# A change to a kernel

A Trainium2 kernel in Tile. Each change is traced through the code before it is run; then its result is given, and at the end why.

## The inputs

From the reference program:

~~~python
D_MODEL = 1024
BATCH = 1
SEQ = 1024
DEPTH = 1
D_MIX = D_MODEL
D_POOL = D_MIX // 2
POOL_WINDOWS = (2, 4, 8, 16)
N_POOL_GROUPS = len(POOL_WINDOWS)
POOL_GROUP = D_POOL // N_POOL_GROUPS
HEAD_DIM = 64
D_ATTN = D_MIX - D_POOL
N_HEADS = D_ATTN // HEAD_DIM
N_KV_HEADS = 2
GQA_GROUP = N_HEADS // N_KV_HEADS
D_KV = N_KV_HEADS * HEAD_DIM
WINDOW = 128
BLOCK = 128
IN_WIDTHS = (D_POOL, D_POOL, D_ATTN, D_KV, D_KV, D_ATTN)
D_IN = sum(IN_WIDTHS)
EPS = 1e-6
NEG_INF = -1e30
CHUNK = 64
Q_BLOCK = 128
H_FOX = 8
H_CHK = 8
W_FOX = H_FOX * HEAD_DIM
W_CHK = H_CHK * HEAD_DIM
LEFT_CHUNKS = 8
MAX_REL = 128
N_REL = 2 * MAX_REL + 1
N_BRANCH = 2
D_FF = 4 * D_MODEL
NEG = -1e30
N_IN = 3 * W_FOX + H_FOX + 3 * W_CHK + N_BRANCH * D_MODEL
SPLITS = tuple(np.cumsum([W_FOX, W_FOX, W_FOX, H_FOX, W_CHK, W_CHK, W_CHK]).tolist())
_drawn_inputs = setup_inputs
def setup_inputs(seed=0):
    out = dict(first_inputs(seed))
    for name, value in second_inputs(seed + 1).items():
        if name != "x":
            out[name + "_2"] = value
    return out
def setup_inputs(seed=0):
    import zlib
    import numpy as np
    out = dict(_drawn_inputs(seed))
    spreads = {}
    factors = {'attn_sinks': 5.432,
     'norm1_2': 8.0,
     'rel_bias_2': 3.264,
     'norm2_2': 3.597,
     'final_norm_2': 2.673}
    for name, (base, spread) in spreads.items():
        noise = np.random.default_rng([zlib.crc32(name.encode()), seed]).standard_normal(out[name].shape)
        drawn = base * np.exp(spread * noise) if base else spread * noise
        out[name] = __import__('jax').numpy.asarray(drawn.astype(out[name].dtype))
    for name, factor in factors.items():
        out[name] = (out[name] * factor).astype(out[name].dtype)
    return out
~~~

## The kernel

This version passes the check below. Parts that the changes do not touch are left out, as marked.

~~~python
import heapq
import math
from collections import deque
from contextlib import ExitStack
import concourse.bass as bass
import concourse.tile as tile
from concourse import mybir
from concourse.masks import make_identity
from concourse._compat import with_exitstack
F32 = mybir.dt.float32
F32R = mybir.dt.float32r
I32 = mybir.dt.int32
AF = mybir.ActivationFunctionType
ALU = mybir.AluOpType
PSUM = bass.MemoryType.PSUM
S = 1024
D = 1024
KT = 8
NEG = -1e30
EPS = 1e-6
NU = 95
class Emit:
    def __init__(self, ctx, tc, a):
        self.tc, self.nc, self.a = tc, tc.nc, a
        pool = lambda n, b, **kw: ctx.enter_context(tc.tile_pool(name=n, bufs=b, **kw))
        self.cp = pool("const", 1)
# ... lines 27 to 36 stand in the diff
        self.pending = {}
    def at(self, dt, fn, tag=None):
        self.seq += 1
        heapq.heappush(self.heap, (self.t + dt, self.seq, fn, tag))
        if tag is not None:
            self.pending[tag] = (self.t + dt, self.seq)
    def _pop(self):
        _, q, fn, tag = heapq.heappop(self.heap)
        if tag is not None and self.pending.get(tag, (0, 0))[1] == q:
            del self.pending[tag]
        fn()
    def need(self, tag):
        while tag in self.pending:
            self._pop()
    def flush(self):
        while self.heap:
            self._pop()
    def pe(self, ns):
        self.t += ns
        while self.heap and self.heap[0][0] <= self.t:
            self._pop()
    def u(self, dt=F32, name="u"):
        return self.up.tile([128, 512], dt, name=name, tag="u")
    def row(self, name="r"):
        return self.sp.tile([128, 1040], F32, name=name, tag="r")
    def stat(self, n=4, name="st"):
        return self.st.tile([128, 8], F32, name=name, tag="st")
    def mmt(self):
        return self.mmp.tile([128, 512], F32, name="mm", tag="mm")
    def mm(self, out, lhsT, rhs, start, stop):
# ... lines 67 to 72 left out
    def hi(self, out, in_):
        self.nc.scalar.copy(out, in_)
    def lo(self, out, in0, hi, eng=None):
        (eng or self.nc.vector).tensor_tensor(out=out, in0=in0, in1=hi.bitcast(F32), op=ALU.subtract)
    def rstd(self, ss, n=1):
        p = self.nc.gpsimd
        y = self.stat(name="ry")[:, 0:n]
        p.tensor_scalar(out=y, in0=ss, scalar1=1.0 / D, scalar2=EPS, op0=ALU.mult, op1=ALU.add)
        p.tensor_tensor(out=y, in0=y, in1=self.mhalf[:, 0:n], op=ALU.pow)
        return y
class Weights:
# ... lines 84 to 87 left out
    def add(self, name, halves):
        self.index[name] = len(self.specs)
        self.specs.append((name, halves))
    def _dma(self):
        i = self.n_dma
        self.n_dma += 1
        tiles = []
        for src, k in self.specs[i][1]:
            r = self.e.u(name="wr")
            self.e.nc.sync.dma_start(out=r.rearrange("p (k f) -> p k f", k=k), in_=src)
            tiles.append(r)
        self.raw[i] = tiles
    def want(self, i_split, i_dma):
        n = len(self.specs)
        while self.n_dma <= min(max(i_dma, i_split), n - 1):
            self._dma()
        while self.n_split <= min(i_split, n - 1):
# ... lines 105 to 107 left out
            for r in self.raw.pop(i):
# ... lines 109 to 111 left out
                out.append((h, l))
            self.parts[self.specs[i][0]] = out
    def get(self, name, ahead=None):
        i = self.index[name]
        a = self.ahead_split if ahead is None else ahead
        self.want(i + a, i + max(a, self.ahead_dma))
        return self.parts[name]
    def pop(self, name):
        return self.parts.pop(name)
class Filler:
    def __init__(self, items):
        self.items = deque(items)
        self.done = set()
        self.cur = None
    def step(self):
        while True:
            if self.cur is None:
                if not self.items:
                    return None
                key, fn = self.items.popleft()
                self.cur = (key, fn())
            try:
                return next(self.cur[1])
# ... lines 135 to 140 stand in the diff
            if d is None:
                return
            ns -= d
    def ensure(self, keys):
        for k in keys:
            while k not in self.done:
                if self.step() is None:
                    assert k in self.done, k
        self.pump(0)
def run(gen):
    for _ in gen:
        pass
class Group:
    def __init__(self, e, kind, h, G, needs=()):
        self.e, self.kind, self.h, self.G, self.needs = e, kind, h, G, needs
        self.qs = list(range(4 * G, 4 * G + 4))
        back = {"swa": 1, "fox": 7, "chk": 4}[kind]
        self.k0 = {i: max(0, i - back) for i in self.qs}
        cols = {}
        for i in self.qs:
            for kb in range(self.k0[i], i + 1):
                cols.setdefault(kb, []).append(i)
        if kind == "chk" and G == 1:
            self.kbs = [3, 4, 2, 5, 1, 6, 0, 7]
        else:
# ... lines 166 to 171 stand in the diff
def block_kernel(ctx: ExitStack, tc: tile.TileContext, a: dict):
    e = Emit(ctx, tc, a)
    nc = e.nc
    W = Weights(e)
    ctx.enter_context(tc.manual_schedule())
    V, ACT, POOL, SY = nc.vector, nc.scalar, nc.gpsimd, nc.sync
    x_d, out_d = a["x"][0], a["out"][0]
    w_in, w_in2 = a["w_in"][0], a["w_in_2"][0]
# ... lines 180 to 186 left out
    W.add("k", colunit(w_in, 1536))
    W.add("v", colunit(w_in, 1664))
    W.add("q0", colunit(w_in, 1024))
    for p in range(4):
        W.add(f"ag{p}", colunit(w_in, 1792 + 128 * p))
        if p < 3:
            W.add(f"q{p + 1}", colunit(w_in, 1024 + 128 * (p + 1)))
        W.add(f"u{p}", colunit(w_in, 128 * p))
        W.add(f"pg{p}", colunit(w_in, 512 + 128 * p))
    for ch in range(2):
        for j in range(4):
            W.add(f"wo{ch}{j}", [rowhalf(a["w_out"][0], kt, ch) for kt in (2 * j, 2 * j + 1)])
    W.add("va0", colunit(w_in2, 1024, 256))
    W.add("ka0", colunit(w_in2, 512))
    W.add("qa0", colunit(w_in2, 0))
    fill2 = []
    for p in range(8):
        nm, c = ("a", 0) if p < 4 else ("c", 1544)
        pn, cn = ("a", 0) if p + 1 < 4 else ("c", 1544)
        if p + 1 < 8:
            fill2 += [(f"k{pn}{(p + 1) % 4}", cn + 512 + 128 * ((p + 1) % 4), "k"),
                      (f"q{pn}{(p + 1) % 4}", cn + 128 * ((p + 1) % 4), "q")]
        if p == 1:
            fill2.append(("va1", 1024 + 256, "v"))
        if p == 3:
            fill2.insert(len(fill2) - 2, ("vc0", 1544 + 1024, "v"))
        if p == 5:
            fill2.append(("vc1", 1544 + 1024 + 256, "v"))
        for j in range(2):
            fill2.append((f"g{2 * p + j}", 3080 + 128 * (2 * p + j), "g"))
    for name, c, kind in fill2:
        W.add(name, colunit(w_in2, c, 256 if kind == "v" else 128))
    for j in range(8):
        wa, wb = a["w_branch_a_2"][0], a["w_branch_b_2"][0]
        W.add(f"ab{j}", [(w[:, j * 128:(j + 1) * 128].rearrange("(k p) f -> p k f", p=128), 4) for w in (wa, wb)])
    for ch in range(2):
        for j in range(4):
            W.add(f"wp{ch}{j}", [rowhalf(a["w_out_2"][0], kt, ch) for kt in (2 * j, 2 * j + 1)])
    for c in range(8):
        for f in range(4):
            W.add(f"up{c}{f}", colunit(w_up, c * 512 + f * 128))
        for f in range(4):
            W.add(f"dn{c}{f}", [rowhalf(w_down, 4 * c + f, ch) for ch in range(2)])
    cp = e.cp
    xrows = []
    def load_x(t, eng):
        r = e.row("x")
        eng.dma_start(out=r[:, 0:D], in_=x_d[t * 128:(t + 1) * 128, :])
        return r
    xr = {t: load_x(t, SY if t % 2 == 0 else ACT) for t in range(4)}
    W.want(-1, 1)
    gains = cp.tile([128, 3, 8], F32, name="gains")
    for i, n in enumerate(("norm_pre", "norm1_2", "norm2_2")):
# ... lines 240 to 249 left out
    POOL.memset(e.mhalf, -0.5)
    zr = cp.tile([128, 128], F32R, name="zr")
    POOL.memset(zr.bitcast(F32), 0.0)
    def load_consts():
        SY.dma_start(out=sinks, in_=a["attn_sinks"].to_broadcast([128, 8]))
        SY.dma_start(out=dist, in_=a["c_dist"])
        SY.dma_start(out=ratio, in_=a["c_ratio"])
        SY.dma_start(out=pscale, in_=a["pool_scale"][0].rearrange("(k p) -> p k", p=128))
        SY.dma_start(out=fb, in_=a["forget_bias_2"].rearrange("o h -> h o"))
        V.tensor_scalar(out=pscale, in0=pscale, scalar1=0.5, scalar2=None, op0=ALU.mult)
        V.tensor_scalar(out=nsinks, in0=sinks, scalar1=-1.0, scalar2=None, op0=ALU.mult)
    def sumsq(src, acc):
        j = e.ssp.tile([128, 1024], F32, name="junk", tag="S")
        n = src.shape[-1]
        ACT.activation(j[:, 0:n], src, AF.Square, accum_out=acc)
    hT = {}
    def transpose_half(half, xs, gi, key):
        for k in range(KT):
            ps = e.tp.tile([128, 512], F32, name="tp", tag="T")
            for j in range(4):
                e.tr(ps[:, j * 128:(j + 1) * 128], xs[4 * half + j][:, k * 128:(k + 1) * 128], ident)
# ... lines 271 to 274 left out
            def f(ps=ps, h=h, l=l, g=g):
                V.scalar_tensor_tensor(out=l, in0=ps, scalar=g, in1=h.bitcast(F32), op0=ALU.mult, op1=ALU.subtract)
            e.at(500, f, (key, half, k))
            yield 436.0
# ... lines 279 to 282 left out
    def g_T(name, half, key, evac, pop=False, ahead=None):
        parts = W.get(name, ahead)
        ps = e.mmt()
        for k in range(KT):
            wh, wl = parts[k // 4]
            c = slice((k % 4) * 128, (k % 4) * 128 + 128)
            e.need((key, half, k))
            h, l = hT[key, half, k]
            e.mm(ps, wh[:, c], h, k == 0, False)
            e.mm(ps, wh[:, c], l, False, False)
            e.mm(ps, wl[:, c], h, False, k == KT - 1)
            yield 650.0
# ... lines 295 to 297 left out
    def unit(name, key, evac):
        yield from g_T(name, 0, key, evac)
        yield from g_T(name, 1, key, evac, pop=True)
# ... lines 301 to 308 left out
    def split(src, key=None, dt=0.0, store=None, eng=None):
# ... lines 310 to 329 left out
    def k_evac2(kind, p):
        def evac(ps, half):
            kl = e.u(F32R, "kl")
            for j in range(2):
# ... lines 334 to 339 left out
                def f(kh=kh, r=r, j=j):
                    o = slice(64 * (1 - j), 64 * (1 - j) + 64)
                    ACT.copy(kh[o], ps[r])
                    V.tensor_tensor(out=kl[r], in0=ps[r], in1=kh[r].bitcast(F32), op=ALU.subtract)
                e.at(600 + 400 * j, f, ("k", kind, h, half))
        return evac
    def k_evac1(ps, half):
        for j in range(2):
# ... lines 348 to 351 left out
            ACT.copy(kh[0:64], ps[r])
            def f(kh=kh, kl=kl, r=r, j=j):
                ACT.copy(kh[64:128], ps[r])
                V.tensor_tensor(out=kl[0:64], in0=ps[r], in1=kh[0:64].bitcast(F32), op=ALU.subtract)
            e.at(600 + 400 * j, f, ("k", "swa", j, half))
    vT = {}
    def v_evac1(ps, half):
        t = e.u(name="vT")
        ACT.copy(t, ps)
        vT[half] = t
    def v_finish1(half):
        ps = e.tp.tile([128, 512], F32, name="tp", tag="T")
# ... lines 364 to 366 left out
        for j in range(2):
            v = e.u(F32R, "v")
            vv = v.rearrange("p (a d) -> p a d", d=128)
            src = ps[:, j * 256:(j + 1) * 256].rearrange("p (a d) -> p a d", d=64)
            ACT.copy(vv[:, :, 0:64], src)
            def f(vv=vv, src=src):
                V.tensor_tensor(out=vv[:, :, 64:128], in0=src, in1=vv[:, :, 0:64].bitcast(F32), op=ALU.subtract)
            e.at(500, f, ("v", "swa", half))
# ... lines 375 to 377 left out
        yield 436.0
    def g_V(kind, g, t, last):
        name = f"v{kind[0] if kind == 'chk' else 'a'}{g}"
        parts = W.get(name)
        half, c = t // 4, slice((t % 4) * 128, (t % 4) * 128 + 128)
        ps = e.mmt()
        for k in range(KT):
            wh, wl = parts[k // 2]
            cc = slice((k % 2) * 256, (k % 2) * 256 + 256)
            e.need(("h1", half, k))
            h, l = hT["h1", half, k]
            e.mm(ps[:, 0:256], h[:, c], wh[:, cc], k == 0, False)
            e.mm(ps[:, 0:256], h[:, c], wl[:, cc], False, False)
            e.mm(ps[:, 0:256], l[:, c], wh[:, cc], False, k == KT - 1)
            yield 327.0
# ... lines 393 to 396 left out
        src = ps[:, 0:256].rearrange("p (a d) -> p a d", d=64)
        ACT.copy(vv[:, :, 0:64], src)
        def f():
            V.tensor_tensor(out=vv[:, :, 64:128], in0=src, in1=vv[:, :, 0:64].bitcast(F32), op=ALU.subtract)
        e.at(600, f, ("v", kind, g, t))
        for j in range(4):
            Vt[kind, 4 * g + j, t] = v[:, j * 128:(j + 1) * 128]
    def unit_V(kind, g):
        for t in range(8):
            yield from g_V(kind, g, t, t == 7)
    cb, cT = {}, [None]
    def fox_D(g, i):
        h, w = g.h, (i + 1) * 128
        if (h not in cb):
            cb[h] = [e.u(name="cb") for _ in range(2)]
            for j in range(2):
                SY.dma_start(out=cb[h][j], in_=a["c_d"][h:h + 1, j * 512:(j + 1) * 512].to_broadcast([128, 512]))
        d = e.u(name="sb") if g.G == 0 else e.row("sb")
# ... lines 415 to 418 left out
        POOL.affine_select(out=d[:, w - 128:w], in_=d[:, w - 128:w], pattern=[[-1, 128]], compare_op=ALU.is_ge,
# ... lines 420 to 423 left out
    def att_A(g, j):
        kind, h, i = g.kind, g.h, g.qs[j]
# ... lines 426 to 431 left out
        ps = e.ssp.tile([128, 1024], F32, name="S", tag="S")
        e.need(("q", kind, h, i // 4))
# ... lines 434 to 436 left out
        for half in range(2):
# ... lines 438 to 440 left out
            e.need(("k", kind, hk, half))
            c = slice(lo - 512 * half, hi - 512 * half)
            e.mm(ps[:, lo:hi], q, KH[kind, hk, half][:, c], True, False)
            e.mm(ps[:, lo:hi], q[rows], KL[kind, hk, half][:, c], False, True)
# ... lines 445 to 451 left out
        else:
            d = e.row("sb") if w > 512 else e.u(name="sb")
# ... lines 454 to 459 left out
        def f1():
            V.tensor_tensor_reduce(out=d[:, 0:w], in0=ps[:, k0:k1], in1=b, op0=ALU.add, op1=ALU.min,
                                   scale=sc, scalar=3e38, accum_out=nm)
            if kind == "swa":
                V.tensor_tensor(out=nm, in0=nm, in1=nsinks[:, h:h + 1], op=ALU.min)
        def f2():
            ACT.activation(d[:, 0:w], d[:, 0:w], AF.Exp, bias=nm, scale=-1.0, accum_out=g.sm[:, j:j + 1])
            if kind == "swa":
                ACT.activation(g.rc[:, 4 + j:5 + j], nm, AF.Exp, bias=sinks[:, h:h + 1], scale=1.0)
        def f3():
            s = g.sm[:, j:j + 1]
            if kind == "swa":
# ... lines 472 to 484 stand in the diff
        e.need(("pt", kind, h, g.G, kb))
        if n == 0:
            g.O = e.op.tile([128, 512], F32, name="O", tag="O")
            if kind == "swa":
                e.mm(g.O, zr, KH["swa", 0, 0], True, False)
        hk, vk = (h // 4, ("v", "swa", kb // 4)) if kind == "swa" else (h, ("v", kind, h // 4, kb))
        e.need(vk)
        v = Vt[kind, hk, kb]
        last = n == g.nb - 1
        e.mm(g.O[:, c], v, pth[:, c], n == 0 and kind != "swa", False)
        e.mm(g.O[:, c], v, ptl[:, c], False, last)
        if last:
            o_done(g)
    def att_B(g, n, lag=2):
        kb = g.kbs[n]
        kind, h = g.kind, g.h
        qs = g.cols[kb]
        ps = e.tp.tile([128, 512], F32, name="tp", tag="T")
        for i in qs:
            e.need(("p", kind, h, i))
            o = (kb - g.k0[i]) * 128
            e.tr(ps[:, (i % 4) * 128:(i % 4) * 128 + 128], g.sb[i][:, o:o + 128], ident)
        c = slice((qs[0] % 4) * 128, (qs[-1] % 4) * 128 + 128)
# ... lines 508 to 513 stand in the diff
        if n == g.nb - 1:
            g.sb.clear()
    def o_done(g):
        kind, h, G = g.kind, g.h, g.G
        p, j = h // 2, h % 2
        if (kind, p, G) not in OT:
            OT[kind, p, G] = e.u(name="oT")
        dst = OT[kind, p, G]
        tmp = e.u(name="otmp")
        O = g.O
        def f1():
            ACT.copy(tmp[0:64], O[64:128])
        def f2():
            V.tensor_tensor(out=dst[64 * j:64 * j + 64], in0=O[0:64], in1=tmp[0:64], op=ALU.add)
            if j == 1:
# ... lines 529 to 534 stand in the diff
            na = 4 if g else 0
            nb = prev.nb if prev else 0
# ... lines 537 to 543 stand in the diff
                    order.append(("B", ib))
# ... lines 545 to 567 stand in the diff
        ss = e.stat(name="ss")
        for j, t in enumerate(ts):
            xt = xr[t][:, 0:D]
            if j % 2 == 0:
                sumsq(xt, ss[:, j:j + 1])
            else:
                jn = e.ssp.tile([128, 1024], F32, name="junk", tag="S") if False else e.row("junk")[:, 0:D]
                V.scalar_tensor_tensor(out=jn, in0=xt, scalar=1.0, in1=xt, op0=ALU.mult, op1=ALU.mult,
                                       accum_out=ss[:, j:j + 1])
        r = e.rstd(ss[:, 0:len(ts)], len(ts))
        for j, t in enumerate(ts):
            xt = xr[t][:, 0:D]
            if j % 2 == 0:
                V.tensor_scalar(out=xt, in0=xt, scalar1=r[:, j:j + 1], scalar2=None, op0=ALU.mult)
            else:
                ACT.activation(xt, xt, AF.Copy, scale=r[:, j:j + 1])
    prep_x(range(4))
    W.want(0, 2)
    for t in (4, 5):
        xr[t] = load_x(t, SY)
    load_consts()
    run(transpose_half(0, xr, 0, "h0"))
    for t in (6, 7):
        xr[t] = load_x(t, SY)
    qsc = [[2.0 ** (2 * p + j - 2) for j in range(2)] for p in range(4)]
    run(g_T("k", 0, "h0", k_evac1))
    prep_x(range(4, 8))
    run(transpose_half(1, xr, 0, "h0"))
    run(g_T("v", 0, "h0", v_evac1))
    run(g_T("q0", 0, "h0", q_evac("swa", 0, qsc[0], False)))
    run(g_T("k", 1, "h0", k_evac1, pop=True))
    run(v_finish1(0))
    run(g_T("v", 1, "h0", v_evac1, pop=True))
    run(g_T("q0", 1, "h0", q_evac("swa", 0, qsc[0], False), pop=True))
    run(v_finish1(1))
    pw = {}
    def load_pw():
        r = e.u(name="wr")
        SY.dma_start(out=r.rearrange("p (g f) -> p g f", g=4), in_=a["pool_w"][0].rearrange("g p f -> p g f"))
        h, l = e.u(F32R, "pwh"), e.u(F32R, "pwl")
        e.at(3000, lambda: (e.hi(h, r), e.lo(l, r, h, POOL)), "pw")
        pw["h"], pw["l"] = h, l
    load_pw()
    yT, sg_a, sg_p, pooled = {}, {p: {} for p in range(4)}, {p: {} for p in range(4)}, {}
    ut = {}
    def u_evac(g):
        def evac(ps, half):
            if half == 0:
                ut[g] = e.row("u")
                POOL.memset(ut[g][:, 0:16], 0.0)
            ACT.copy(ut[g][:, 16 + 512 * half:528 + 512 * half], ps)
            if half == 1:
                e.at(800, lambda: pool_sums(g), ("pool", g))
        return evac
    def pool_sums(g):
        src = ut.pop(g)
        cur, w, n = src, 2 << g, 1
        while n < w:
            nxt = e.row("s")
            a0 = 2 * n - 1
            V.tensor_tensor(out=nxt[:, a0:1040], in0=cur[:, a0:1040], in1=cur[:, a0 - n:1040 - n], op=ALU.add)
            cur = nxt
            n *= 2
        V.tensor_tensor(out=cur[:, 16:32], in0=cur[:, 16:32], in1=ratio[:, 16 * g:16 * g + 16], op=ALU.mult)
        V.scalar_tensor_tensor(out=cur[:, 16:1040], in0=cur[:, 16:1040], scalar=1.0 / w, in1=src[:, 16:1040],
                               op0=ALU.mult, op1=ALU.subtract)
        for half in range(2):
            pooled[g, half] = split(cur[:, 16 + 512 * half:528 + 512 * half], ("pl", g, half), 0.0, eng=POOL)
    def pool_out(g):
        e.need("pw")
        e.need(("pool", g))
        for half in range(2):
            e.need(("pl", g, half))
# ... lines 641 to 643 left out
            e.mm(ps, pw["h"][:, c], ph, True, False)
            e.mm(ps, pw["h"][:, c], pl, False, False)
            e.mm(ps, pw["l"][:, c], ph, False, True)
            yield 650.0
            e.need((f"pg{g}", half))
            sg = sg_p[g].pop(half)
            y = e.u(name="y")
            def f(ps=ps, sg=sg, y=y):
                V.scalar_tensor_tensor(out=y, in0=ps, scalar=pscale[:, g:g + 1], in1=sg, op0=ALU.mult, op1=ALU.mult)
            e.at(50, f)
            yT[g, half] = split(y, ("y", g, half), 700.0, eng=POOL)
    def pair_done(kind, p, G):
        o = OT.pop((kind, p, G))
        if kind == "swa":
            e.need((f"ag{p}", G))
            sg = sg_a[p].pop(G)
            V.scalar_tensor_tensor(out=o, in0=o, scalar=0.5, in1=sg, op0=ALU.mult, op1=ALU.mult)
            yT[4 + p, G] = split(o, ("y", 4 + p, G), 600.0)
            if G == 1:
# ... lines 663 to 665 left out
        else:
            pair_done2(kind, p, G, o)
    items = []
    for p in range(4):
        items.append((f"ag{p}", lambda p=p: unit(f"ag{p}", "h0", silu_evac(sg_a[p], f"ag{p}"))))
        if p < 3:
            items.append((f"q{p + 1}", lambda p=p: unit(f"q{p + 1}", "h0", q_evac("swa", p + 1, qsc[p + 1], False))))
        items.append((f"u{p}", lambda p=p: unit(f"u{p}", "h0", u_evac(p))))
        items.append((f"pg{p}", lambda p=p: unit(f"pg{p}", "h0", silu_evac(sg_p[p], f"pg{p}"))))
        if p > 0:
            items.append((f"po{p - 1}", lambda p=p: pool_out(p - 1)))
    groups = [Group(e, "swa", 2 * p + j, G, (f"q{p}",) if p and j == 0 and G == 0 else ())
              for p in range(4) for j in range(2) for G in range(2)]
    for g in groups:
        if g.h % 2 == 1:
# ... lines 681 to 687 stand in the diff
    e.flush()
    KH.clear(), KL.clear(), Vt.clear(), pts.clear()
    run(pool_out(3))
    drop_h("h0")
    def n_group(ps, lhs, half, t, wparts, kts, ch=None):
        c = slice((t % 4) * 128, (t % 4) * 128 + 128)
        n = len(kts)
        for i, k in enumerate(kts):
            h, l = lhs[k, half]
            wh, wl = wparts[k]
            e.mm(ps, h[:, c], wh, i == 0, False)
            e.mm(ps, h[:, c], wl, False, False)
            e.mm(ps, l[:, c], wh, False, i == n - 1)
            yield 650.0
    gpost = e.row("gp")
    SY.dma_start(out=gpost[:, 0:D], in_=a["norm_post"].to_broadcast([128, D]))
    y0, ssy = {}, {}
    wo_order = [4, 5, 6, 0, 1, 2, 7, 3]
    def out1(ch):
        wp = {}
        for j in range(4):
            parts = W.get(f"wo{ch}{j}", 3 - j)
            wp[2 * j], wp[2 * j + 1] = parts
            W.pop(f"wo{ch}{j}")
        base = W.index[f"wo{ch}3"]
        for t in range(8):
            if ch == 0:
                W.want(base + min(4, (t + 1) // 2 + 0), base + 6)
            else:
                W.want(base + min(3, t // 2), base + min(4, t // 2 + 1))
            for k in wo_order:
                e.need(("y", k, t // 4))
# ... lines 720 to 726 stand in the diff
            ssy[t] = e.stat(name="ssy")
            ACT.copy(y0[t], ps)
            e.at(600, lambda: sumsq(y0[t], ssy[t][:, 0:1]))
            return
# ... lines 731 to 754 stand in the diff
                V.tensor_scalar(out=xs[:, 512 * j:512 * j + 512], in0=xt[j], scalar1=r, scalar2=None, op0=ALU.mult)
# ... lines 756 to 775 stand in the diff
                e.need((tagk, t))
            yield from transpose_half(half, src, gi, key)
# ... lines 778 to 785 stand in the diff
        SY.dma_start(out=r[:, 0:64].rearrange("p (k f) -> p k f", k=8),
                     in_=w_in2[:, 1536:1544].rearrange("(k p) f -> p k f", p=128))
        ws = [e.u(F32R, "wf") for _ in range(2)]
        for j, w in enumerate(ws):
# ... lines 790 to 803 stand in the diff
            e.mm(ps, w, l, False, k == KT - 1)
            yield 436.0
        c = slice(512 * half, 512 * half + 512)
        if half == 0:
            ft["f"], ft["t"] = e.row("f"), e.row("ft")
        f, t = ft["f"], ft["t"]
        ACT.copy(t[0:8, c], ps[32:40])
        def fn():
            V.scalar_tensor_tensor(out=f[0:8, c], in0=ps[0:8], scalar=fb, in1=t[0:8, c], op0=ALU.add, op1=ALU.add)
        e.at(700, fn, ("f", half))
    def decay():
        e.need(("f", 1))
        f, t = ft.pop("f"), ft.pop("t")
        b = e.row("fu")
        f8, t8, b8 = f[0:8, 0:S], t[0:8, 0:S], b[0:8, 0:S]
        ACT.activation(t8, f8, AF.Abs)
        ACT.activation(t8, t8, AF.Exp, scale=-1.0)
        V.tensor_scalar(out=f8, in0=f8, scalar1=0.0, scalar2=None, op0=ALU.min)
        V.tensor_scalar(out=b8, in0=t8, scalar1=1.0, scalar2=None, op0=ALU.add)
        def f1():
            c = e.row("fc")
            c8 = c[0:8, 0:S]
            V.scalar_tensor_tensor(out=t8, in0=b8, scalar=-1.0, in1=t8, op0=ALU.add, op1=ALU.subtract)
            ACT.activation(c8, b8, AF.Ln)
            V.tensor_tensor(out=f8, in0=f8, in1=t8, op=ALU.add)
            V.tensor_tensor(out=f8, in0=f8, in1=c8, op=ALU.subtract)
            V.memset(t8, 1.0)
            V.tensor_tensor_scan(out=c8, data0=t8, data1=f8, initial=0.0, op0=ALU.mult, op1=ALU.add)
            SY.dma_start(out=a["c_d"], in_=c8)
            ft["c"] = c
        def f2():
            c = ft.pop("c")
            ps = e.tp.tile([128, 512], F32, name="tp", tag="T")
            for i in range(8):
                e.nc.tensor.transpose(ps[:, 8 * i:8 * i + 8], c[0:8, i * 128:(i + 1) * 128], ident[0:8, 0:8])
            cT[0] = cp.tile([128, 64], F32, name="cT")
            V.tensor_copy(cT[0], ps[:, 0:64])
        e.at(3500, f1)
# ... lines 842 to 853 stand in the diff
    decay()
    for t in range(4, 8):
        run(g_V("fox", 0, t, t == 7))
    run(g_T("ka0", 1, "h1", k_evac2("fox", 0), pop=True))
    run(g_T("qa0", 1, "h1", ev["q"]("fox", 0), pop=True))
    def bias_setup():
        r = e.row("rb")
        SY.dma_start(out=r[0:8, 127:383], in_=a["rel_rev"][:, 0:256])
        V.tensor_copy(r[0:8, 0:127], r[0:8, 127:128].to_broadcast([8, 127]))
        SY.dma_start(out=a["e_d"], in_=r[0:8, 0:383])
        for h in range(8):
            SY.dma_start(out=a["k_d"][h].rearrange("(q c) -> q c", c=383), in_=a["e_d"][h:h + 1, :].to_broadcast([128, 383]))
    def bias_load(h):
        b = e.row("bias")
        SY.dma_start(out=b[:, 384:640],
                     in_=a["k_d"][h, 127:127 + 382 * 128].rearrange("(q c) -> q c", c=382)[:, 0:256])
        bias_of[h] = b
        e.at(4000, lambda: (
            V.tensor_copy(b[:, 0:384], b[:, 384:385].to_broadcast([128, 384])),
            POOL.memset(b[64:128, 0:64], NEG),
            POOL.memset(b[0:64, 576:640], NEG),
        ), ("bias", h))
    def g_evac(n):
        def evac(ps, half):
            g = e.u(name="g")
            ACT.activation(g, ps, AF.Tanh, scale=0.5)
            e.at(700, lambda: SY.dma_start(out=a["g_d"][n, half], in_=g), ("g", n, half))
        return evac
    ob = {}
    def pair_done2(kind, p, G, o):
        if kind == "fox":
            SY.dma_start(out=a["o_d"][p, G], in_=o)
        else:
            ob[p, G] = o
        if G == 1:
# ... lines 889 to 898 left out
    for name, c, kd in fill2:
        kind = "fox" if name[1:2] == "a" else "chk"
        if kd == "g":
            items.append((name, lambda name=name: unit(name, "h1", g_evac(int(name[1:])))))
        elif kd == "v":
            items.append((name, lambda name=name, kind=kind: unit_V(kind, int(name[2:]))))
        else:
            p = int(name[2:])
            items.append((name, lambda name=name, kind=kind, p=p, kd=kd: unit(name, "h1", ev[kd](kind, p))))
    groups = []
    for kind, l in (("fox", "a"), ("chk", "c")):
        for p in range(4):
            for j in range(2):
                for G in range(2):
                    nd = ()
                    if j == 0 and G == 0 and not (kind == "fox" and p == 0):
                        nd = (f"k{l}{p}", f"q{l}{p}", f"v{l}{p // 2}") if not (kind == "fox" and p < 2) else (f"k{l}{p}", f"q{l}{p}")
                    groups.append(Group(e, kind, 2 * p + j, G, nd))
# ... lines 917 to 929 stand in the diff
            if g.G == 0 and g.h not in bias_of:
                bias_load(g.h)
            if g.G == 1 and g.h + 1 < 8:
                bias_load(g.h + 1)
            e.need(("bias", g.h))
            if g.G == 0 and g.h:
# ... lines 936 to 943 stand in the diff
    e.flush()
    drop_h("h1")
    oT = {}
    orow = {}
    def oa_load():
        for p in range(4):
            for G in range(2):
                orow[p, G] = e.u(name="oa")
                SY.dma_start(out=orow[p, G], in_=a["o_d"][p, G])
# ... lines 953 to 959 left out
    def g_load(j):
        for half in range(2):
            for b in range(2):
                gt[b, j, half] = e.u(name="gl")
                SY.dma_start(out=gt[b, j, half], in_=a["g_d"][8 * b + j, half])
    def merge():
        g_load(0)
        for j in range(8):
            if j < 7:
                g_load(j + 1)
            parts = W.get(f"ab{j}", 1 if j < 5 else 4)
            for half in range(2):
                ps2 = []
                for b in range(2):
                    ps = e.mmt()
                    wh, wl = parts[b]
                    for k in range(4):
                        c = slice(k * 128, k * 128 + 128)
                        h, l = oT[4 * b + k, half]
                        e.mm(ps, wh[:, c], h, k == 0, False)
                        e.mm(ps, wh[:, c], l, False, False)
                        e.mm(ps, wl[:, c], h, False, k == 3)
                        yield 650.0
                    g = gt.pop((b, j, half))
                    e.at(50, lambda ps=ps, g=g: V.scalar_tensor_tensor(out=g, in0=g, scalar=1.0, in1=ps,
                                                                       op0=ALU.add, op1=ALU.mult))
                    ps2.append(g)
                ga, gb = ps2
                e.at(800, lambda ga=ga, gb=gb: POOL.tensor_tensor(out=ga, in0=ga, in1=gb, op=ALU.add))
                mT[j, half] = split(ga, ("m", j, half), 2300.0)
# ... lines 990 to 996 stand in the diff
    def out2(ch):
        wp = {}
        for t in range(2):
            x2_load(ch, t)
        for j in range(4):
            parts = W.get(f"wp{ch}{j}", 3 - j)
            wp[2 * j], wp[2 * j + 1] = parts
            W.pop(f"wp{ch}{j}")
        base = W.index[f"wp{ch}3"]
        for t in range(8):
            if t + 2 < 8:
                x2_load(ch, t + 2)
            W.want(base + min(4 if ch == 0 else 3, (t + 1) // 2), base + min(5, (t + 1) // 2 + 1))
            for k in range(8):
                e.need(("m", k, t // 4))
            ps = e.mmt()
            yield from n_group(ps, mT, t // 4, t, wp, range(8))
            out2_evac(ch, t, ps)
    def out2_evac(ch, t, ps):
        xt = x2[t, ch]
        if ch == 0:
            ss2[t] = e.stat(name="ss2")
        ss = ss2[t]
        e.at(50, lambda: V.scalar_tensor_tensor(out=xt, in0=ps, scalar=0.5, in1=xt, op0=ALU.mult, op1=ALU.add))
# ... lines 1021 to 1035 stand in the diff
        def evac(ps, half):
            r = e.row("r")
            h, l = e.u(F32R, "fh"), e.u(F32R, "fl")
            r0, r1 = r[:, 0:512], r[:, 512:1024]
            ACT.activation(r0, ps, AF.Relu)
            hid[f, half] = (h, l)
            e.at(600, lambda: V.tensor_tensor(out=r1, in0=r0, in1=r0, op=ALU.mult))
            e.at(1300, lambda: e.hi(h, r1))
            e.at(1900, lambda: e.lo(l, r1, h), ("hid", f, half))
        return evac
    gfin = {}
    def down(c):
        last = c == 7
        wp = {}
        for f in range(4):
            wp[f] = W.get(f"dn{c}{f}", 3 - f)
            W.pop(f"dn{c}{f}")
        base = W.index[f"dn{c}3"]
        for t in range(8):
            W.want(base + (t + 1) // 4, base + (t + 1) // 4 + 2)
            for f in range(4):
                e.need(("hid", f, t // 4))
            for ch in range(2):
                ps = e.mmt()
                yield from n_group(ps, hid, t // 4, t, {f: wp[f][ch] for f in range(4)}, range(4))
                xt = x2[t, ch]
                e.at(50, lambda ps=ps, xt=xt: V.tensor_tensor(out=xt, in0=ps, in1=xt, op=ALU.add))
                if last:
                    if ch == 0:
                        ss2[t] = e.stat(name="ss3")
                    e.at(800, lambda xt=xt, t=t, ch=ch: sumsq(xt, ss2[t][:, ch:ch + 1]))
# ... lines 1067 to 1073 stand in the diff
                        V.scalar_tensor_tensor(out=xt, in0=xt, scalar=r, in1=gfin["g"][:, 512 * j:512 * j + 512],
                                               op0=ALU.mult, op1=ALU.mult)
                        SY.dma_start(out=out_d[t * 128:(t + 1) * 128, 512 * j:512 * j + 512], in_=xt)
                e.at(1700, fin)
    for c in range(8):
        evs = [up_evac(f) for f in range(4)]
        if c == 0:
            for f in range(3):
                run(g_T(f"up{c}{f}", 0, "h2", evs[f], ahead=max(0, 2 - f)))
            run(th(1, xs2, 2, "h2", "xs2")())
            for f in range(3):
                run(g_T(f"up{c}{f}", 1, "h2", evs[f], pop=True, ahead=2))
            run(g_T(f"up{c}3", 0, "h2", evs[3], ahead=3))
            run(g_T(f"up{c}3", 1, "h2", evs[3], pop=True, ahead=4))
        else:
            for f in range(4):
                run(g_T(f"up{c}{f}", 0, "h2", evs[f], ahead=min(4, f + 1)))
                run(g_T(f"up{c}{f}", 1, "h2", evs[f], pop=True, ahead=min(4, f + 2)))
        if c == 7:
            drop_h("h2")
            gfin["g"] = e.row("gf")
            SY.dma_start(out=gfin["g"][:, 0:D], in_=a["final_norm_2"].unsqueeze(0).to_broadcast([128, D]))
        run(down(c))
    e.flush()
_INS = ["x", "w_in", "pool_w", "pool_scale", "attn_sinks", "w_out", "norm_pre", "norm_post", "norm1_2", "w_in_2",
        "forget_bias_2", "w_branch_a_2", "w_branch_b_2", "w_out_2", "norm2_2", "w_up_2",
        "w_down_2", "final_norm_2"]
def kernel(**inputs):
# ... lines 1102 to 1117 left out
    a["out"] = nc.dram_tensor("out_0", (1, S, D), F32, kind="ExternalOutput").ap()
    for n, shape in (("x1_d", (S, D)), ("g_d", (16, 2, 128, 512)), ("o_d", (4, 2, 128, 512)), ("c_d", (8, S)),
# ... lines 1120 to 1125 left out
~~~

## The check

Each version is built for the chip and then run in the instruction-level simulator with its race detector on. The run must end, and the outputs must be finite and agree with the reference within bounds. A version can fail by a data race, a semaphore race, a deadlock, NaN or inf, wrong values, a read of memory that it has not written, or a refusal by the build. The simulator fills memory that was never written with NaN and refuses most reads of bytes that still belong to an earlier tile. Tile gives a tile its slot at its first write; tiles of one tag take their slots in the order in which the code first writes them, while other ready work may be reordered; a deadlock over slots is found when the kernel is built. The race detector takes semaphore waits and drains, with what follows from them, as order. Queue order serves between TensorE's matmuls and transposes, except in the row-tile case below; on another engine it does not order a compute instruction's write after an earlier compute instruction's read, whatever the distance. It also counts as data races, when nothing orders them, two engines on one PSUM bank and 32-partition quadrant, reads included; two matmuls from different row tiles of one tiling mode into one bank and quadrant; and two Pool instructions in which different Q7 cores both read or both write the same 16 partitions, the cores being counted from each operand's start partition. A wait on an engine's compute instruction covers its earlier compute instructions. Most reads of SBUF or PSUM bytes last written under another tensor's name are refused, padding included.

## Change 1, to the kernel above

~~~diff
--- before.py
+++ after.py
@@ -27,10 +27,10 @@
         self.up = pool("half", NU)
         self.sp = pool("row", 6)
         self.st = pool("stat", 12)
-        self.mmp = pool("mm", 3, space=PSUM)
+        self.mmp = pool("mm", 2, space=PSUM)
         self.ssp = pool("ss", 1, space=PSUM)
         self.tp = pool("tp", 2, space=PSUM)
-        self.op = pool("oo", 1, space=PSUM)
+        self.op = pool("oo", 2, space=PSUM)
         self.t = 0.0
         self.seq = 0
         self.heap = []
@@ -135,6 +135,9 @@
             except StopIteration:
                 self.done.add(self.cur[0])
                 self.cur = None
+    def until(self, e, t):
+        while e.t < t and self.step() is not None:
+            pass
     def pump(self, ns):
         while ns > 0:
             d = self.step()
@@ -166,6 +169,7 @@
             self.kbs = sorted(cols)
         self.cols = cols
         self.sb = {}
+        self.ready = {}
         self.nb = len(self.kbs)
         self.na = 4
 @with_exitstack
@@ -472,13 +476,16 @@
                 V.tensor_tensor(out=s, in0=s, in1=g.rc[:, 4 + j:5 + j], op=ALU.add)
             V.reciprocal(g.rc[:, j:j + 1], s)
             V.tensor_scalar(out=d[:, 0:w], in0=d[:, 0:w], scalar1=g.rc[:, j:j + 1], scalar2=None, op0=ALU.mult)
-        L = w * 1.1 + 400
-        e.at(100, f1)
-        e.at(100 + L, f2)
-        e.at(200 + 2 * L, f3, ("p", kind, h, i))
-        if i == g.qs[-1] and g.G == 1:
-            pass
+        t1 = 100
+        t2 = t1 + w * 1.04 + 300
+        t3 = t2 + w * 0.83 + 400
+        e.at(t1, f1)
+        e.at(t2, f2)
+        e.at(t3, f3, ("p", kind, h, i))
+        est["S"] = e.t + t2 + 300
+        g.ready[i] = e.t + t3 + w * 0.52 + 600
     pts = deque()
+    est = {"S": 0.0, "T": deque([0.0, 0.0]), "O": deque([0.0, 0.0])}
     def att_PV():
         g, n, pth, ptl, c, kb = pts.popleft()
         kind, h = g.kind, g.h
@@ -508,6 +515,8 @@
         pth, ptl = e.u(F32R, "pth"), e.u(F32R, "ptl")
         e.at(50, lambda: e.hi(pth[:, c], ps[:, c]))
         e.at(700, lambda: e.lo(ptl[:, c], ps[:, c], pth[:, c]), ("pt", kind, h, g.G, kb))
+        est["T"].append(e.t + 2000)
+        est["T"].popleft()
         pts.append((g, n, pth, ptl, c, kb))
         if len(pts) > lag:
             att_PV()
@@ -529,6 +538,8 @@
                 pair_done(kind, p, G)
         e.at(100, f1)
         e.at(800, f2, ("o", kind, p, G, j))
+        est["O"].append(e.t + 2000)
+        est["O"].popleft()
     def steps(groups):
         prev = None
         for g in list(groups) + [None]:
@@ -537,7 +548,7 @@
             order = []
             ia = ib = 0
             while ia < na or ib < nb:
-                if ib >= nb or (ia < na and ia * (nb + 0.0) <= (ib + 0.0) * na * 0.8):
+                if ib >= nb or (ia < na and ia * nb <= ib * na * 1.25):
                     order.append(("A", ia))
                     ia += 1
                 else:
@@ -545,23 +556,22 @@
                     ib += 1
             for w, n in order:
                 if w == "A":
-                    if n == 0:
-                        yield g.needs
-                    else:
-                        yield ()
+                    yield (g.needs if n == 0 else ()), est["S"]
                     att_A(g, n)
                 else:
-                    yield ()
+                    t = max([prev.ready[i] for i in prev.cols[prev.kbs[n]]] + [est["T"][0]])
+                    if n == 2:
+                        t = max(t, est["O"][0])
+                    yield (), t
                     att_B(prev, n)
             prev = g
         while pts:
-            yield ()
+            yield (), e.t + 1500
             att_PV()
-    def weave(groups, filler, total):
-        n = sum(4 + g.nb for g in groups) + 2
-        each = total / n
-        for needs in steps(groups):
+    def weave(groups, filler, each):
+        for needs, t in steps(groups):
             filler.ensure(needs)
+            filler.until(e, t)
             filler.pump(each)
     SUM = {}
     def prep_x(ts):
@@ -681,7 +691,7 @@
             g.needs = g.needs + (f"ag{g.h // 2}",)
     fl = Filler(items)
     W.ahead_split = 1
-    weave(groups, fl, 15 * 10400.0 * 0.93)
+    weave(groups, fl, 700.0)
     W.ahead_split = 4
     while fl.step() is not None:
         pass
@@ -720,7 +730,7 @@
             ps = e.mmt()
             yield from n_group(ps, yT, t // 4, t, wp, wo_order)
             out1_evac(ch, t, ps)
-    x1s, xs1 = {}, {}
+    xs1, xs_t = {}, {}
     def out1_evac(ch, t, ps):
         if ch == 0:
             y0[t] = e.u(name="y0")
@@ -731,24 +741,23 @@
         xt = [e.u(name="x1") for _ in range(2)]
         for j in range(2):
             SY.dma_start(out=xt[j], in_=x_d[t * 128:(t + 1) * 128, 512 * j:512 * j + 512])
-        y1 = e.u(name="y1")
         ss = ssy.pop(t)
         ya = y0.pop(t)
         sumsq(ps, ss[:, 1:2])
-        ACT.copy(y1, ps)
         def f1():
-            V.tensor_tensor(out=ss[:, 2:3], in0=ss[:, 0:1], in1=ss[:, 1:2], op=ALU.add)
+            y1 = e.u(name="y1")
+            POOL.tensor_tensor(out=ss[:, 2:3], in0=ss[:, 0:1], in1=ss[:, 1:2], op=ALU.add)
             r = e.rstd(ss[:, 2:3])
-            for j, y in enumerate((ya, y1)):
-                V.scalar_tensor_tensor(out=y, in0=y, scalar=r, in1=gpost[:, 512 * j:512 * j + 512],
-                                       op0=ALU.mult, op1=ALU.mult)
-                POOL.tensor_tensor(out=xt[j], in0=xt[j], in1=y, op=ALU.add)
+            for j, (src, y) in enumerate(((ps, y1), (ya, ya))):
+                g = gpost[:, 512 * (1 - j):512 * (1 - j) + 512]
+                V.scalar_tensor_tensor(out=y, in0=src, scalar=r, in1=g, op0=ALU.mult, op1=ALU.mult)
+                V.tensor_tensor(out=xt[1 - j], in0=xt[1 - j], in1=y, op=ALU.add)
         def f2():
             for j in range(2):
                 SY.dma_start(out=a["x1_d"][t * 128:(t + 1) * 128, 512 * j:512 * j + 512], in_=xt[j])
                 sumsq(xt[j], ss[:, 3 + j:4 + j])
         def f3():
-            V.tensor_tensor(out=ss[:, 5:6], in0=ss[:, 3:4], in1=ss[:, 4:5], op=ALU.add)
+            POOL.tensor_tensor(out=ss[:, 5:6], in0=ss[:, 3:4], in1=ss[:, 4:5], op=ALU.add)
             r = e.rstd(ss[:, 5:6])
             xs = e.row("xs")
             for j in range(2):
@@ -756,20 +765,22 @@
             xs1[t] = xs
         e.at(700, f1)
         e.at(4500, f2)
-        e.at(6200, f3, ("xs", t))
+        e.at(7200, f3, ("xs", t))
+        xs_t[t] = e.t + 9000
     run(out1(0))
-    def interleave(main, at_steps):
-        side = []
-        for i, d in enumerate(main):
-            if i in at_steps:
-                side.append(at_steps[i]())
-            if side:
-                try:
-                    next(side[0])
-                except StopIteration:
-                    side.pop(0)
-        for g in side:
-            run(g)
+    def interleave(main, side, start, every):
+        side, n = side(), 0
+        for _ in main:
+            t = start()
+            if side is not None and t is not None and e.t >= t:
+                n += 1
+                if n % every == 0:
+                    try:
+                        next(side)
+                    except StopIteration:
+                        side = None
+        if side is not None:
+            run(side)
     def th(half, src, gi, key, tagk):
         def g():
             for t in range(4 * half, 4 * half + 4):
@@ -778,8 +789,6 @@
             for t in range(4 * half, 4 * half + 4):
                 src.pop(t)
         return g
-    interleave(out1(1), {8 * 5 + 4: th(0, xs1, 1, "h1", "xs")})
-    yT.clear()
     fw = {}
     def load_f():
         r = e.u(name="wr")
@@ -790,14 +799,19 @@
             POOL.memset(w.bitcast(F32), 0.0)
             wv = w.rearrange("p (k f) -> p k f", k=4)
             rv = r[:, 32 * j:32 * j + 32].rearrange("p (k f) -> p k f", k=4)
-            ACT.copy(wv[:, :, 0:8], rv)
-            V.tensor_tensor(out=wv[:, :, 32:40], in0=rv, in1=wv[:, :, 0:8].bitcast(F32), op=ALU.subtract)
+            e.at(4000, lambda wv=wv, rv=rv: ACT.copy(wv[:, :, 0:8], rv))
+            e.at(5000, lambda wv=wv, rv=rv: V.tensor_tensor(out=wv[:, :, 32:40], in0=rv, in1=wv[:, :, 0:8].bitcast(F32),
+                                                            op=ALU.subtract), ("wf", j))
         fw["w"] = ws
+    load_f()
+    interleave(out1(1), th(0, xs1, 1, "h1", "xs"), lambda: xs_t.get(3), 2)
+    yT.clear()
     ft = {}
     def g_f(half):
         ps = e.mmt()
         for k in range(KT):
             e.need(("h1", half, k))
+            e.need(("wf", k // 4))
             h, l = hT["h1", half, k]
             w = fw["w"][k // 4][:, (k % 4) * 128:(k % 4) * 128 + 128]
             e.mm(ps, w, h, k == 0, False)
@@ -842,12 +856,10 @@
         e.at(12000, f2, "decay")
     qa_sc = [0.125, 0.125]
     ev = {"k": k_evac2, "q": lambda kind, p: q_evac(kind, p, qa_sc, True)}
-    load_f()
     run(g_f(0))
     for t in range(4):
         run(g_V("fox", 0, t, False))
     run(g_T("ka0", 0, "h1", k_evac2("fox", 0)))
-    run(interleave_gen := iter(()))
     run(th(1, xs1, 1, "h1", "xs")())
     run(g_T("qa0", 0, "h1", ev["q"]("fox", 0)))
     run(g_f(1))
@@ -917,13 +929,6 @@
     fl = Filler(items)
     e.need("decay")
     bias_setup()
-    orig_A = att_A
-    def weave2(groups, filler, total):
-        n = sum(4 + g.nb for g in groups) + 2
-        each = total / n
-        for needs in steps(groups):
-            filler.ensure(needs)
-            filler.pump(each)
     base_A = att_A
     def att_A_chk(g, j):
         if g.kind == "chk" and j == 0:
@@ -936,8 +941,7 @@
                 bias_of.pop(g.h - 1, None)
         base_A(g, j)
     att_A = att_A_chk
-    tot = sum(20800.0 if kd == "v" else 10400.0 for _, _, kd in fill2)
-    weave2(groups, fl, tot * 0.97)
+    weave(groups, fl, 700.0)
     W.ahead_split = 1
     while fl.step() is not None:
         pass
@@ -990,7 +994,7 @@
             W.pop(f"ab{j}")
     run(merge())
     oT.clear()
-    x2, ss2, xs2 = {}, {}, {}
+    x2, ss2, xs2, xs2_t = {}, {}, {}, {}
     def x2_load(ch, t):
         x2[t, ch] = e.u(name="x2")
         SY.dma_start(out=x2[t, ch], in_=a["x1_d"][t * 128:(t + 1) * 128, ch * 512:(ch + 1) * 512])
@@ -1021,15 +1025,16 @@
         e.at(800, lambda: sumsq(xt, ss[:, ch:ch + 1]))
         if ch == 1:
             def f3():
-                V.tensor_tensor(out=ss[:, 2:3], in0=ss[:, 0:1], in1=ss[:, 1:2], op=ALU.add)
+                POOL.tensor_tensor(out=ss[:, 2:3], in0=ss[:, 0:1], in1=ss[:, 1:2], op=ALU.add)
                 r = e.rstd(ss[:, 2:3])
                 xs = e.row("xs")
                 for j in range(2):
                     V.tensor_scalar(out=xs[:, 512 * j:512 * j + 512], in0=x2[t, j], scalar1=r, scalar2=None, op0=ALU.mult)
                 xs2[t] = xs
             e.at(1700, f3, ("xs2", t))
+            xs2_t[t] = e.t + 4500
     run(out2(0))
-    interleave(out2(1), {8 * 5: th(0, xs2, 2, "h2", "xs2")})
+    interleave(out2(1), th(0, xs2, 2, "h2", "xs2"), lambda: xs2_t.get(3), 2)
     mT.clear()
     hid = {}
     def up_evac(f):
@@ -1067,7 +1072,7 @@
             if last:
                 def fin(t=t):
                     ss = ss2.pop(t)
-                    V.tensor_tensor(out=ss[:, 2:3], in0=ss[:, 0:1], in1=ss[:, 1:2], op=ALU.add)
+                    POOL.tensor_tensor(out=ss[:, 2:3], in0=ss[:, 0:1], in1=ss[:, 1:2], op=ALU.add)
                     r = e.rstd(ss[:, 2:3])
                     for j in range(2):
                         xt = x2[t, j]
~~~

### Trace

**Step 1. Hunks in order.**
- Pools: tag `mm` 3→2 PSUM slots, tag `O` 1→2.
- `Filler.until` and `Group.ready`: new, time only.
- `att_A`: f1/f2/f3 delays recomputed, `est["S"]` and `g.ready` written.
- `att_B`, `o_done`: `est["T"]`, `est["O"]` rotated.
- `steps`/`weave`: ratio 0.8→1.25, yields (needs, time), `pump(700)`.
- `out1_evac`: the ACT copy of `ps` to `y1` is gone, V reads `ps` directly in f1; the small adds move to POOL, the residual add to V; f3 goes 6200→7200; `xs_t[t] = e.t + 9000`.
- `interleave`: the side generator starts by time and advances once per 2 main steps; used in `out1(1)` and `out2(1)`.
- `load_f`: moved before `out1(1)`, its split deferred under tag `("wf", j)`.
- `weave2` removed; `out2_evac` and `fin` put the statistic add on POOL; `xs2_t` added.

**Step 2. PSUM space.** Is it exceeded? mm 2 + S one slot of two banks (1024 fp32) + T 2 + O 2 = 8 banks. Before it was 3+2+2+1 = 8. It fits exactly.

**Step 3. Two `mm` slots.** Is any `ps` still unread when the second tile after it is first written? `k_evac2` reads last at +1000, and the next tile takes 8×650 = 5200. `g_V` reads at +600 against 8×327. `g_f` reads at +700 against 8×327. `down` reads at +50 against 4×650. In `out1_evac` f1 reads at +700 against 5200. `merge` queues its read at +50. Each of these readers is emitted by the end of the following tile, so two slots are likely to do.

**Step 4. Names and estimates.** `est` is made in the enclosing body before any `att_A` call. Each deque starts with 2 entries, and append plus popleft keeps 2. `prev.ready[i]` is set for all four i before any B of that group, since B runs on `prev`. At `n == 2` with lag 2, the first PV writes O; `est["O"][0]` exists. No missing key.

**Step 5. New operands.** `POOL.tensor_tensor` on `ss[:,0:1]` and `ss[:,1:2]` works on SBUF `stat` tiles written by ACT `accum_out`, so no PSUM reaches Pool. In f1, j=0 gives src=`ps`, g=`gpost[512:1024]`, target `xt[1]`; j=1 gives `ya`, `gpost[0:512]`, `xt[0]`. Halves match channels, and V has one PSUM input. `load_f`: `memset` comes first, then the deferred copy and subtract, and `g_f` calls `e.need(("wf", k // 4))` for both j. That closes on the need.

**Step 6. Filler pace.** Does the new pace hold many more `half` tiles? `pump(700)` with 650 steps runs two steps, 1300. The old swa value 15·10400·0.93/138 ≈ 1051 also ran two. A and B mostly alternate, so `until` adds a few steps, chiefly in the first group. The shift is small; the whole `half` total cannot be formed from the printed lines.

**Step 7. Rows in the attention.** Tag `r` has 6 slots. fox G=1 takes 4 rows, and the neighbouring G=0 groups use `u`. chk G=1 takes 4 + bias h + bias h+1 = 6. All B of the previous G=1 group are emitted during the G=0 group between, whatever the ratio. It holds, with no slot spare.

**Step 8. Rows in `out1(1)`.** Here the same 6 slots hold `gpost`, read by f1 up to t=7, and one `xs` per t. `gpost`, xs0..xs3 and xs4 make 6. xs5 is the seventh, so it needs one of xs0..xs3 released. `transpose_half` reads all four rows in every k (`xs[4 * half + j][:, k * 128:...]`), so none is released before k=7. Are the eight side steps emitted before f3 of t=5?

Take time from the start of `out1(1)`, using the printed 650 per main step and 436 per side step (`e.mm` itself is left out).
- evac 3 occurs after 32 steps, at 20800, so `xs_t[3]` = 29800.
- Main step 46 reaches 29900: n=1, no advance.
- Step 47, at 30550: n=2, side k=0, ends at 30986.
- Step 48, at 31636, ends t=5. evac 5 runs there, so f3 of t=5 is due at 31636+7200 = 38836.
- Each later side step comes every 2·650+436 = 1736: k=1 at 32722, k=3 at 36194, k=4 at 37930, k=5 at 39666, k=6 at 41402, k=7 at 43138.

At 38836 only k=0..4 have been emitted, so the answer is no, by some 4300 ns.

**Step 9. Is a late reader alone harmless?** PE could still run ahead while V waits, so the cycle must be shown. V reaches `V.tensor_scalar(out=xs[:, 0:512] ...)` for xs5 and waits for a row slot, which needs the k=7 transposes. The T pool has 2 slots. k=5 takes k=3's slot and k=6 takes k=4's; the `l` evacuations of those are due at 36694 and 38430, ahead of the blocked V instruction. k=7 needs k=5's tile. Its `l` reader is `V.scalar_tensor_tensor` queued at `e.at(500, f, ...)`, due at 40166, behind xs5 on V. The Trainium skill ("PSUM — Partial Sum Buffer") states that VectorE's queue is strict FIFO. So V waits for PE k=7, PE waits for T, and T waits for V. `manual_schedule()` leaves the written order in force, so the later V read is not expected to be hoisted.

**Step 10. Was the old pacing free of this?** The old side started at i=44 and advanced each step. k=7 ended at 52·650 + 8·436 = 37288. evac 5 came at 31200 + 4·436 = 32944, with f3 at 39144. All readers preceded xs5 there, so the count agrees with a passing version and the new order is the difference.

**Step 11. `out2(1)`.** There is no `gpost` here, so xs6 is the seventh. Start is at 25300, k=0 near 26400 and k=7 near 38600. evac 6 comes near 39000 and f3 about 1700 later. That place closes.

**Step 12. Weighing.** PSUM space, legality, halves and the `wf` need hold. The row pool in `out1(1)` forms a V–PE cycle over xs5, xs0..xs3 and the T slots, on every schedule that keeps the written order. The residual doubt lies in the unseen `mm`/`tr` time charges, with a margin of thousands of ns. The forecast is a slot deadlock found when the kernel is built.

Verdict before the run: it deadlocks (chance of passing: 12 in 100).

### Result

The version deadlocked.

~~~text
DeadlockException: Deadlock detected!
Tile xs_4033 (needed by I-4034, InstTensorScalarPtr from kernel.py::764) is waiting for a slot of tag 'r' of pool 'row' (bufs=6); all of that tag's slots are held by gp_3254, xs_3720, xs_3773, xs_3834, xs_3887, xs_3965.
Tile tp_4076 (needed by I-4077, InstMatmult from kernel.py::71) is waiting for a slot of tag 'T' of pool 'tp' (bufs=2); all of that tag's slots are held by tp_4037, tp_4061.
If the tiles on a line above must be live at the same time, raise bufs= for their tag or give some of them another tag.
  line 1127, in kernel: with _tile.TileContext(nc) as tc:
~~~

## Trying a fix

Steps 8 and 9 found this: `xs_4033` is xs5, `gp_3254` and five `xs` tiles fill tag `r`, and `tp_4076` is k=7 behind k=5 and k=6. All eight transposes must precede xs5; advancing `out1(1)` every step supplies that without moving its timed start.

~~~diff
--- before.py
+++ after.py
@@ -805,5 +805,5 @@
         fw["w"] = ws
     load_f()
-    interleave(out1(1), th(0, xs1, 1, "h1", "xs"), lambda: xs_t.get(3), 2)
+    interleave(out1(1), th(0, xs1, 1, "h1", "xs"), lambda: xs_t.get(3), 1)
     yT.clear()
     ft = {}
~~~

The side now starts at 29900. Transpose k=0 ends at 30336 and k=7, at 1086 apiece, at 37938; its V reader is due at 38438. The evacuation of t=5 comes at 32508, so xs5 is due at 39708, some 1270 ns later. The `out2(1)` count already closes. The risks are that thin margin, unseen charges, and the `half` pool with `wr` and both `wf` tiles held through `out1(1)`; later attention could still hide a fault. Chance of passing: 79 in 100.

The patched version passed the check.

The build and check now pass, so the patch cures the fault; it was not run on a chip. It gives up the two-step spread of the `h1` transposes in `out1(1)`. The unchanged `every` of 2 in `out2(1)` passes too. "advancing `out1(1)` every step" should name the side generator. "`wr` and both `wf` tiles held through `out1(1)`" is false of `wr`: its last read is due 5000 in. "All eight transposes must precede xs5" is stricter than the two T slots need: once the V readers of k=0 to k=5 stand before xs5, k=6 and k=7 can take their slots without V. The reader of k=5 is due at 36266 in the patched version, 3442 ns before xs5, and at 40166 in the failing one, after xs5 at 38836. These times too leave out the charges in `e.mm` and `e.tr`.

## Why change 1 failed

A tile's slot comes free only after its last reader, so under the written order, which `manual_schedule()` leaves in force, when no other slot of the tag can come free that reader must not need work that stands behind the waiting write on its engine. The message reports such a wait on both sides. Before the change, a side generator advanced on every step wrote all the readers ahead of the blocked write, even with `gpost` in a row.

On a chip. The build stops while the instructions are being ordered, so no program exists and nothing reaches a chip.

The trace in hindsight. The forecast was right. Steps 8 and 9 decided it: xs5 as the seventh row, then the V, PE and T cycle. Their times recount exactly, though the charges in `e.mm` and `e.tr` are left out.

Step 11 is false in "evac 6 comes near 39000": 56·650 + 8·436 = 39888. The place still closes, since k=7 ends at 38588, and the patched version leaves it as it was and passes.

Step 6's "The shift is small" was a guess about `half` tiles. The patched version keeps the attention pacing, the two `mm` slots and the 4 + 2 rows of chk, and passes, which bears out steps 3 and 7 and shows that the `half` pool, open in step 6, is large enough. The failing build alone would not: it stopped in `out1(1)`, before chk.

To carry over. When a change slows or delays the generator whose last step frees a group of slots, recount how many tiles of that tag the main stream writes before that step, long-lived ones included, and whether a reader that frees those slots needs anything that the blocked writer's engine does only later, such as freeing the reader's PSUM slots.
